# A change to a kernel

A Trainium2 kernel in raw Bass. Each change is traced through the code before it is run; then its result is given, and at the end why.

## The inputs

From the reference program:

~~~python
D_MODEL = 1024
BATCH = 1
SEQ = 512
DEPTH = 1
DEC_BATCH = 8
DEC_SEQ = 4
PAST_LEN = 512
PAGE_SIZE = 128
HEAD_DIM = 64
HEADS_PER_GROUP = 8
GROUP_WINDOWS = (128, 512, 2048)
GROUP_DILATIONS = (1, 4, 16)
N_GROUPS = 3
ATTN_HEADS = N_GROUPS * HEADS_PER_GROUP
ATTN_WIDTH = ATTN_HEADS * HEAD_DIM
ATTN_OUT_WIDTH = HEADS_PER_GROUP * HEAD_DIM
ROPE_THETA = 10000.0
CONV_DIM = D_MODEL
CONV_WIDTH = 31
N_BRANCHES = 2
IN_COLS = 3 * ATTN_WIDTH + 2 * CONV_DIM + N_BRANCHES * D_MODEL
PEER_HEADS = 8
N_KEYS = 128
N_EXPERTS = N_KEYS * N_KEYS
PEER_TOPK = 16
PEER_QDIM = 256
PEER_HALF = PEER_QDIM // 2
PEER_BLOCK = 256
RMS_EPS = 1e-6
LN_EPS = 1e-5
kernel_name = 'conformer_dilated_peer_hybrid_step'
F32 = jnp.float32
_drawn_inputs = setup_inputs
def setup_inputs(seed: int = 0) -> dict:
    key = jax.random.key(seed)
    ks = jax.random.split(key, 24)
    def nrm(k, shape, scale):
        return jax.random.normal(k, shape, F32) * scale
    lens = [min(w, PAST_LEN) for w in GROUP_WINDOWS]
    return {
        'x_prompt': nrm(ks[0], (BATCH, SEQ, D_MODEL), 1.0),
        'x_sample': nrm(ks[1], (DEC_BATCH, DEC_SEQ, D_MODEL), 1.0),
        'cache_kv_g1': nrm(ks[2], (DEPTH, DEC_BATCH, lens[0], 2, HEADS_PER_GROUP, HEAD_DIM), 1.0),
        'cache_kv_g2': nrm(ks[3], (DEPTH, DEC_BATCH, lens[1], 2, HEADS_PER_GROUP, HEAD_DIM), 1.0),
        'cache_kv_g3': nrm(ks[4], (DEPTH, DEC_BATCH, lens[2], 2, HEADS_PER_GROUP, HEAD_DIM), 1.0),
        'state_conv': nrm(ks[5], (DEPTH, DEC_BATCH, CONV_WIDTH - 1, CONV_DIM), 0.5),
        'norm1_w': 1.0 + nrm(ks[6], (DEPTH, D_MODEL), 0.02),
        'w_in': nrm(ks[7], (DEPTH, D_MODEL, IN_COLS), D_MODEL ** -0.5),
        'q_norm_w': 1.0 + nrm(ks[8], (DEPTH, HEAD_DIM), 0.02),
        'k_norm_w': 1.0 + nrm(ks[9], (DEPTH, HEAD_DIM), 0.02),
        'conv_w': nrm(ks[10], (DEPTH, CONV_WIDTH, CONV_DIM), CONV_WIDTH ** -0.5),
        'conv_b': nrm(ks[11], (DEPTH, CONV_DIM), 0.02),
        'conv_ln_g': 1.0 + nrm(ks[12], (DEPTH, CONV_DIM), 0.02),
        'conv_ln_b': nrm(ks[13], (DEPTH, CONV_DIM), 0.02),
        'w_conv_proj': nrm(ks[14], (DEPTH, CONV_DIM, D_MODEL), CONV_DIM ** -0.5),
        'w_attn_proj': nrm(ks[15], (DEPTH, ATTN_OUT_WIDTH, D_MODEL), ATTN_OUT_WIDTH ** -0.5),
        'w_out': nrm(ks[16], (DEPTH, D_MODEL, D_MODEL), D_MODEL ** -0.5),
        'norm2_w': 1.0 + nrm(ks[17], (DEPTH, D_MODEL), 0.02),
        'w_peer_q': nrm(ks[18], (DEPTH, D_MODEL, PEER_HEADS * PEER_QDIM), D_MODEL ** -0.5),
        'peer_sub_keys': nrm(ks[19], (DEPTH, PEER_HEADS, 2, N_KEYS, PEER_HALF), PEER_HALF ** -0.5),
        'expert_u': nrm(ks[20], (DEPTH, N_EXPERTS, D_MODEL), D_MODEL ** -0.5),
        'expert_v': nrm(ks[21], (DEPTH, N_EXPERTS, D_MODEL), PEER_HEADS ** -0.5),
    }
def setup_inputs(seed=0):
    import zlib
    import numpy as np
    out = dict(_drawn_inputs(seed))
    spreads = {}
    factors = {'q_norm_w': 19.938,
     'k_norm_w': 3.663,
     'conv_ln_g': 7.74,
     'conv_ln_b': 12.724,
     'norm2_w': 8.834}
    for name, (base, spread) in spreads.items():
        noise = np.random.default_rng([zlib.crc32(name.encode()), seed]).standard_normal(out[name].shape)
        drawn = base * np.exp(spread * noise) if base else spread * noise
        out[name] = __import__('jax').numpy.asarray(drawn.astype(out[name].dtype))
    for name, factor in factors.items():
        out[name] = (out[name] * factor).astype(out[name].dtype)
    return out
~~~

## The kernel

This version passes the check below. Parts that the changes do not touch are left out, as marked.

~~~python
from contextlib import ExitStack
import numpy as np
import concourse.bass as bass
from concourse import mybir
F32 = mybir.dt.float32
U32 = mybir.dt.uint32
ALU = mybir.AluOpType
ACT = mybir.ActivationFunctionType
AX = mybir.AxisListType.X
P = 128
D = 1024
DC = D // P
SEQ = 512
NT = SEQ // P
NB, NS = 8, 4
# ... lines 16 to 18 left out
HD, HG, NG = 64, 8, 3
# ... lines 20 to 23 left out
TAPS = 31
PAD = TAPS - 1
KEYS, TOPK, PH, HALF = 128, 16, 8, 128
# ... lines 27 to 31 left out
QUAD = 4
SUB = P // QUAD
# ... lines 34 to 53 left out
    for at in range(3):
# ... lines 55 to 89 left out
def blocks_of(t):
    return [b for _, some in rounds(t) for b in some]
def runs(some):
    out = []
    for at, (g, u) in enumerate(some):
        if out and out[-1][1] == g and out[-1][2] + out[-1][3] == u:
            out[-1][3] += 1
        else:
            out.append([at, g, u, 1])
# ... lines 99 to 102 left out
PH_OF = {t: p for p, some in enumerate(PAIRS) for t in some}
# ... lines 104 to 106 left out
STEP_TILES = (0, 1, NT, 2, 3)
J_ORDER = {0: (0, 1, 2, 3), 1: (0, 1, 2, 3), NT: (0,), 2: (2, 3, 1, 0), 3: (2, 3, 1, 0)}
PER_HEAD = TOPK // QUAD
def all_steps():
    return [(t, h, j, s) for t in STEP_TILES for h in range(PH) for j in J_ORDER[t] for s in range(PER_HEAD)]
ST = all_steps()
STEPS = len(ST)
BASE = {t: ST.index((t, 0, J_ORDER[t][0], 0)) for t in STEP_TILES}
LAST_OF = {(t, j): BASE[t] + len(J_ORDER[t]) * PER_HEAD * (PH - 1) + PER_HEAD * n + PER_HEAD - 1 for t in STEP_TILES for n, j in enumerate(J_ORDER[t])}
def finishes():
    out = []
    for t in STEP_TILES:
        for b in (0, 1):
            ends = [LAST_OF[t, j] for j in J_ORDER[t] if j // 2 == b]
            if ends:
                out.append((max(ends), t, b))
    return sorted(out)
FIN = finishes()
def copies_made():
    out = {}
    for n, (t, j) in enumerate((t, j) for t in PAIRS[1] for j in J_ORDER[t]):
        out.setdefault(max(slot_before(t, j) + 4, BASE[2] - LAG + 4 + 2 * n), []).append((n, t, j))
    return out
FIN_NO = {(t, b): f for f, (_, t, b) in enumerate(FIN)}
def fin_before(t, b):
    of = [f for f, (_, u, c) in enumerate(FIN) if c == b and STEP_TILES.index(u) < STEP_TILES.index(t)]
    return of[-1] if of else None
def slot_before(t, j):
    of = [u for u in STEP_TILES[:STEP_TILES.index(t)] if j in J_ORDER[u]]
    return LAST_OF[of[-1], j] if of else None
DVE_COST = {"G": 0.45, "q1": 0.55, "q2": 1.15, "q3": 1.45, "S": 0.65, "M": 1.6, "E": 0.5, "LM": 2.8, "LN": 2.6, "a": 1.4, "c": 0.7, "w": 0.7, "N1": 1.3}
PE_SHARE = 0.55, 0.45
RING = 6
GROUPS = 8
USW = 2 * P + 28
LEAD_V, LEAD_A = 2, 1
LAG = 16
MADE = copies_made()
MADE_NO = {(t, j): n for some in MADE.values() for n, t, j in some}
MM = {"glu": 8, "qkv": 8, "gate": 8, "cp": 8, "ap": 4, "wo": 8, "wq": 8}
PE_COST = {"XT": 1.4, "U": 0.8, "W": 0.8, "C": 5.2, "Q": 1.1, "S": 1.2, "T": 1.4, "O": 3.0, "H": 0.4, "L1": 4.0, "L2": 4.0, "MT": 1.4, "HT": 1.4, "QT": 1.4, "SC": 2.0,
           "DS": 9.0, "DN": 4.0, "DT": 1.4, "DV": 12.0, "DH": 3.0, "ND": 0.5}
RANK = ("mm", "X0", "X1", "XT", "G", "U", "W", "B", "q1", "v", "g", "q3", "q2", "c", "a", "w", "LM", "LV", "Q", "E", "CE", "P", "O", "C", "H", "M", "T", "S", "L1", "LS", "L2", "LN", "LA",
        "MT", "N0", "ND", "NP", "N1", "HT", "k", "SC", "QT", "DS", "DN", "DM", "DT", "DV", "DE", "DH", "uo", "ko", "vo", "hs", "ro", "so", "hl", "kv", "ul")
ORDER = {k: n for n, k in enumerate(RANK)}
def plan():
    units, tasks = [], {}
    def put(tick, task):
        tasks.setdefault(int(tick), []).append(task)
    now, ends = 0, {}
    def use(t, kind, *rest):
        nonlocal now
        n, u = MM[kind], (kind, t, *rest)
        some = [(0, n)] if t == NT else [(k, k + 2) for k in range(0, n, 2)]
        for k in some:
            put(now, ("mm", u, *k))
            now += 1
        ends[u] = now - 1
        return now - 1
    def each(p, kind, *rest):
        units.append((kind, p, *rest))
        for t in PAIRS[p]:
            yield t, use(t, kind, *rest)
# ... lines 170 to 174 left out
    for p in range(2):
        if p == 0:
            for n, t in enumerate(PAIRS[0]):
# ... lines 178 to 266 left out
        for j in range(2):
            for t, e in each(p, "wo", j):
# ... lines 269 to 276 left out
                put(e + 3 + s, ("N1", t))
# ... lines 278 to 281 left out
        for j in range(4):
            for t, e in each(p, "wq", j):
                put(e + 1, ("k", t, j))
                put(e + 2, ("QT", t, j))
                put(e + 4, ("SC", t, j))
# ... lines 287 to 296 left out
    return units, [sorted(tasks.get(n, []), key=lambda v: ORDER[v[0]]) for n in range(now)], ends
UNITS, TICKS, ENDS = plan()
UNIT_NO = {s: u for u, s in enumerate(UNITS)}
def in_order(*names):
    return [v for tick in TICKS for v in tick if v[0] in names]
USES = [v[1] for v in in_order("mm") if v[2] == 0]
USE_NO = {u: n for n, u in enumerate(USES)}
NTH = {v: n for name in {v[0] for tick in TICKS for v in tick} for n, v in enumerate(in_order(name))}
XS = [v[1] for v in in_order("M")]
XN = {x: n for n, x in enumerate(XS)}
GLU = [v[1:] for v in in_order("G")]
QK = [v[1:] for v in in_order("q1")]
QK_NO = {s: e for e, s in enumerate(QK)}
def unit_of(u):
    return UNIT_NO[(u[0], PH_OF[u[1]], *u[2:])]
def last_use(n):
    s = UNITS[n]
    return USE_NO[(s[0], PAIRS[s[1]][-1], *s[2:])]
def tick_phase(n):
    return 0 if n < ENDS[0] else 1
START = ENDS["wq", 0, 0] + 8
def pe_cost(v):
    if v[0] == "mm":
        if v[1][1] == NT:
            return 2.2
        return {"qkv": 0.7}.get(v[1][0], 0.89) * (v[3] - v[2])
    return PE_COST.get(v[0], 0.0)
def step_marks():
    cost = np.array([sum(map(pe_cost, tick)) + 0.1 for tick in TICKS])
    marks = [0] * len(TICKS)
    early = np.cumsum(cost[START + 7:ENDS[0]])
    for n in range(START + 7, ENDS[0]):
# ... lines 329 to 336 stand in the diff
    return QUAD if t == NT else 1
def item_list():
    out = []
    for t in STEP_TILES:
        for h in range(0, PH, heads_at_once(t)):
            at = 40 + 16 * h if t == NT else BASE[t] - 16 + 16 * h
            out.append((-1 if (t, h) == (0, 0) else at, t, h))
    return sorted(out)
ITEMS = item_list()
ITEM_NO = {(t, h + k): q for q, (_, t, h) in enumerate(ITEMS) for k in range(heads_at_once(t))}
SCORE_LOADS = np.cumsum([0 if q == 0 else heads_at_once(t) for q, (_, t, _) in enumerate(ITEMS)])
PIECES = 7
PARTS = {}
for _q, (_at, _t, _h) in enumerate(ITEMS):
    for _p in range(PIECES):
        if _at >= 0:
            PARTS.setdefault(_at + _p, []).append((_q, _p))
SCORES_AT = {ITEMS[q - 1][0] + 3 if q > 2 and (t, h) != (2, 0) else max(at - 3, 0): q for q, (at, t, h) in enumerate(ITEMS) if at >= 0}
def place_picks():
    tail = {}
    for q, (at, _, _) in enumerate(ITEMS):
        n = START if q == 0 else next((n for n in range(START, len(TICKS)) if MARK[n] + LEAD_V > at + PIECES - 1), len(TICKS)) + 2
        if n < len(TICKS):
            TICKS[n].append(("P", q))
            TICKS[n].sort(key=lambda v: ORDER[v[0]])
# ... lines 362 to 368 left out
class Uses:
    def __init__(self, keys, readers, banks=1):
        self.no = {k: n for n, k in enumerate(keys)}
# ... lines 372 to 375 left out
        for r in readers:
            seen[r] += 1
            self.count.append(seen[r])
    def bank(self, key):
        return self.no[key] % self.banks
    def freed(self, key):
        n = self.no[key]
        return self.by[n], self.count[n]
# ... lines 384 to 412 left out
    return Uses(USES, [z_reader(s) for s in USES], 2), Uses(sk, sr, 2), Uses(tk, [READ_BY_A] * len(tk)), Uses(ok, [READ_BY_V] * len(ok))
ZB, SB, TB, OB = bank_uses()
# ... lines 415 to 446 left out
        at = {}
# ... lines 448 to 459 left out
def program(nc, a, sc):
    with ExitStack() as ctx:
# ... lines 462 to 472 left out
        rep = sb("rep", [P, 4, D])
# ... lines 474 to 504 left out
        x1s, h2s = kvr[:, 0:2 * D].rearrange("p (a d) -> p a d", a=2), kvr[:, 2 * D:4 * D].rearrange("p (a d) -> p a d", a=2)
# ... lines 506 to 564 left out
        zb = [ps("z0"), ps("z1")]
        sbk = [ps("s0"), ps("s1")]
        tpb, ob = ps("t"), ps("o")
# ... lines 568 to 575 left out
        z_ready, z_free = sem("z_ready"), [sem("z_free_v"), sem("z_free_a")]
        s_ready, s_free = sem("s_ready"), [sem("s_free_v"), sem("s_free_a")]
        tp_ready, tp_free = sem("tp_ready"), sem("tp_free")
        o_ready, o_free = sem("o_ready"), sem("o_free")
# ... lines 580 to 587 left out
        mix_ready, n_sq, n_rs, h2_ready, row_out, drow_out = sem("mix_ready"), sem("n_sq"), sem("n_rs"), sem("h2_ready"), sems("row_out", 2), sem("drow_out")
# ... lines 589 to 595 left out
        dot_ready, gel_ready, by_ready, fold_ready = sem("dot_ready"), sem("gel_ready"), sem("by_ready"), sem("fold_ready")
        v_used, y_ready = sem("v_used"), sem("y_ready")
        rep_made, rep_ready = sem("rep_made"), sem("rep_ready")
        def buffer(u):
            return wts[:, u % 2, 0:UNIT_WIDTH[UNITS[u][0]]]
        def own_rows(j):
            return ident[:, SUB * j:SUB * (j + 1)]
        def o_last(p, hp):
            return max(OB.no["O", HG * t + 2 * hp + 1] for t in PAIRS[p] if t != NT) + 1
        def o_phase(p):
            return max(OB.no["O", x] for x in XS if PH_OF[pair(x)[0]] == p) + 1
        def out_last(table, p, hp):
            return max(table[t, hp] for t in PAIRS[p] if (t, hp) in table)
        def freed(eng, pool, by_sems, key):
            by, n = pool.freed(key)
            eng.wait_ge(by_sems[by], n)
# ... lines 612 to 625 left out
        def _(eng):
# ... lines 627 to 633 left out
            def kv_rows(g, w, t, hp):
                if t == NT:
                    return a[f"kv{g}s"][0].rearrange("b s w h e -> (b s) w (h e)")[:, w, P * hp:P * (hp + 1)]
                lo = 0 if g == 0 else P * t
# ... lines 638 to 659 left out
            def load_rep(t, j):
                before = slot_before(t, j)
                if before is not None:
                    eng.wait_ge(dot_ready, before + 1)
# ... lines 664 to 667 left out
                for r in range(QUAD):
                    eng.dma_start(rep[SUB * r:SUB * (r + 1), j, :], sc["h2"][P * t + SUB * j:P * t + SUB * (j + 1), :]).then_inc(rep_in[j], 16)
# ... lines 670 to 673 left out
            def load_residual(f):
# ... lines 675 to 683 left out
                for c in range(QUAD):
                    eng.dma_start(xg[SUB * c:SUB * (c + 1), f % 2, 0:n, :], rows[:, :, 256 * c:256 * (c + 1)]).then_inc(xg_in[f % 2], 16)
            def store(f):
# ... lines 687 to 690 left out
                for c in range(QUAD):
                    eng.dma_start(rows[:, :, 256 * c:256 * (c + 1)], xg[SUB * c:SUB * (c + 1), f % 2, 0:n, :]).then_inc(y_out[f % 2], 16)
# ... lines 693 to 723 left out
            for n, tick in enumerate(TICKS):
# ... lines 725 to 731 left out
                for p in range(2):
                    if n == ENDS["late", p]:
                        eng.wait_ge(o_free, o_phase(p))
# ... lines 735 to 741 left out
                        if p == 0:
                            eng.dma_start(pt[:, D:D + 2 * P], a["taps"]).then_inc(taps_in, 16)
                            for j in range(2):
                                eng.wait_ge(ub_out[j], max(UB_OUT[i] for i, (t, _) in enumerate(GLU) if i % 2 == j and PH_OF[t] == 0))
# ... lines 746 to 751 left out
                if n == ENDS["cp", NT, 1]:
                    eng.wait_ge(conv_v, DC * TAPS)
                    for c in range(QUAD):
                        row = slice(SUB * c, SUB * (c + 1))
                        eng.dma_start(x1d[row, :].rearrange("p (h x) -> p h x", h=2), xs.rearrange("t (h c x) -> t c h x", h=2, c=QUAD)[:, c]).then_inc(dlate_in, 16)
                        eng.dma_start(w2d[row, :].rearrange("p (h x) -> p h x", h=2),
                                      a["norm2_w"].rearrange("o (h c x) -> o c h x", h=2, c=QUAD)[:, c].to_broadcast([SUB, 2, P])).then_inc(dlate_in, 16)
                for v in tick:
                    if v[0] == "uo":
# ... lines 761 to 763 left out
                        if t == 1:
                            eng.dma_start(sc["uh"][:, 2 * P * c:2 * P * (c + 1)], ub[P - SUB:P, i % 2, :]).then_inc(ub_out[i % 2], 16)
                        elif t < NT:
                            eng.dma_start(a["conv_p"][0, 0][:, 2 * P * c:2 * P * (c + 1)], ub[P - PAD:P, i % 2, :]).then_inc(ub_out[i % 2], 16)
                        else:
                            for r in range(QUAD):
                                lo = 2 * P * c + 64 * r
                                eng.dma_start(a["conv_s"][0][:, PAD - NS:PAD, lo:lo + 64], ub[SUB * r:SUB * (r + 1), i % 2, 0:64]).then_inc(ub_out[i % 2], 16)
# ... lines 772 to 806 left out
                    elif v[0] == "ro":
                        t = v[1]
                        eng.wait_ge(h2_ready, NTH["N1", t] + 1)
# ... lines 810 to 815 left out
                        elif t in PAIRS[0]:
                            eng.dma_start(sc["h2"][P * t:P * (t + 1), :], h2s[:, t % 2, :]).then_inc(row_out[t % 2], 16)
# ... lines 818 to 853 left out
        def _(eng):
            links = [0]
            def link(ins):
                links[0] += 1
                ins.then_inc(chain_p, 1)
# ... lines 859 to 863 left out
            def conv_sample(last):
                out = feat("y", NT).rearrange("p c (b s) -> p c b s", s=NS)
                for tap in range(taps[0], last):
                    w = cw[:, :, tap:tap + 1].unsqueeze(3).to_broadcast([P, DC, NB, NS])
                    win = uS[:, :, :, tap:tap + NS]
                    if tap == 0:
                        eng.wait_ge(tp_free, TB.no["U", NT, 3] + 1)
                        link(eng.tensor_tensor(out, win, w, ALU.mult))
                        ins = eng.tensor_tensor(out, out, cb.unsqueeze(2).unsqueeze(3).to_broadcast([P, DC, NB, NS]), ALU.add)
                    else:
                        link(eng.tensor_tensor(dtm, win, w, ALU.mult))
                        ins = eng.tensor_tensor(out, out, dtm, ALU.add)
                    ins.then_inc(conv_d, 1)
# ... lines 877 to 896 left out
            for n, tick in enumerate(TICKS):
                if n >= START:
                    steps_upto(MARK[n - 1] + RING)
                for v in tick:
                    if v[0] == "X0":
                        t = v[1]
                        m = tile_rows(t)
                        eng.wait_ge(xsq, NTH[v] + 1)
# ... lines 905 to 911 left out
                    elif v[0] == "N0" and v[1] != NT:
                        eng.wait_ge(n_sq, NTH[v] + 1)
# ... lines 914 to 920 left out
        def _(eng):
# ... lines 922 to 924 left out
            def use_begins(u):
# ... lines 926 to 931 left out
                elif u == ("cp", t, 0):
                    eng.wait_ge(act_ready, NTH["LA", NT if t == NT else PH_OF[t]] + 1)
# ... lines 934 to 962 left out
            def scores(x, r):
# ... lines 964 to 974 left out
                for at, g, u, c in runs(rounds(t)[r][1]):
                    for w in range(2):
                        lo = HD * w
                        mm = eng.matmul(banks[w][:, P * at:P * (at + c)], qT[lo:lo + HD, hp % 2, t % 2, g, :], kT[lo:lo + HD, hp % 2, g, P * u:P * (u + c)], start=True, stop=True)
                mm.then_inc(s_ready, 2)
            def weigh(x):
                t, hp, w = pair(x)
                some = blocks_of(t)
# ... lines 983 to 1022 left out
            def sample_weigh(bt, half):
                if half == 0:
                    bank_free(eng, OB, [o_free, o_free], ("DV", bt))
                    eng.wait_ge(tp_free, TB.no["DT", bt, 1] + 1)
                    freed(eng, ZB, z_free, ("qkv", NT, HP - 1, 2))
                for b4 in range(4):
                    eng.wait_ge(k_in[b4], 16 * (4 * bt + 2 + half + 1))
                for x in range(3 * half, 4 * half + 3):
                    for b4 in range(4):
# ... lines 1032 to 1035 left out
                        mm = eng.matmul(ob[SMP * b4:SMP * (b4 + 1), :], of, rows, start=(x == 0), stop=(x == 6))
# ... lines 1037 to 1040 left out
            def shift(c, k):
# ... lines 1042 to 1047 left out
                for t in PAIRS[1]:
                    freed(eng, ZB, z_free, ("glu", t, c))
                eng.wait_ge(uh_in[c % 2], 16 * (c // 2 + 1))
                ch = slice(SUB * k, SUB * (k + 1))
                for q in range(QUAD):
                    to = bank[SUB * q:SUB * (q + 1), :]
                    eng.matmul(to[:, 0:SUB - 1 - q], last_u[c % 2][:, ch], cst[0:SUB, C_ID + 1 + q:C_ID + SUB], start=True, stop=True)
                for i, t in enumerate(PAIRS[1]):
                    for q in range(QUAD):
                        lo = SUB - 1 - q + P * i
                        mm = eng.matmul(bank[SUB * q:SUB * (q + 1), lo:lo + P], ub[:, NTH["G", t, c] % 2, ch], ident, start=True, stop=True)
                mm.then_inc(s_ready if k % 2 else tp_ready, 1)
            def convolve(c, m):
                bank_free(eng, OB, [o_free, o_free], ("C", c, m))
                eng.wait_ge(diag_ready, 2 * c + m + 1)
                eng.wait_ge(tp_free, TB.no["W", c, 4 * m + 2] + 1)
                freed(eng, SB, s_free, ("W", c, 4 * m + 3))
                for g in range(GROUPS):
                    for k in range(QUAD):
                        mm = eng.matmul(ob[SUB * k:SUB * (k + 1), 0:2 * P], diag[m][:, k, g, :], shifted[:, 4 * m + k, 4 * g:4 * g + 2 * P],
                                        start=(g == 0), stop=(g == GROUPS - 1))
                mm.then_inc(o_ready, 1)
            def spread(q):
                bank_free(eng, OB, [o_free, o_free], ("P", q))
                eng.wait_ge(ig_ready, q + 1)
                for r in range(QUAD):
                    by = igm[:, :, :, PER_HEAD * r:PER_HEAD * (r + 1)].rearrange("p j w s -> p (j w) s")
                    to = ob[SUB * r:SUB * (r + 1), 0:2 * PER_HEAD * QUAD].rearrange("p (x s) -> p x s", s=PER_HEAD)
                    mm = eng.matmul(to, cst[:, C_FOLD:C_FOLD + SUB], by, start=True, stop=True)
                mm.then_inc(o_ready, 1)
            def copy_rows(n, t, j):
                if n:
                    eng.wait_ge(rep_ready, n)
                else:
                    eng.wait_ge(h2_ready, NTH["N1", 3] + 1)
                    for u in USES[-2:]:
                        freed(eng, ZB, z_free, u)
                for q in range(2):
                    for c in range(QUAD):
                        mm = eng.matmul(zb[q][SUB * c:SUB * (c + 1), :], own_rows(j), h2s[:, t % 2, 512 * q:512 * (q + 1)], start=True, stop=True)
                mm.then_inc(rep_made, 1)
            done = [0]
            def steps_upto(last):
                for i in range(done[0], last):
                    if i in TAIL_PICKS:
                        spread(TAIL_PICKS[i])
                    for made in MADE.get(i, ()):
                        copy_rows(*made)
                    t, h, j, s = ST[i]
                    b, col = j // 2, 256 * (j % 2)
                    if h == 0 and s == 0 and J_ORDER[t].index(j) % 2 == 0:
                        f = fin_before(t, b)
                        if f is not None:
                            eng.wait_ge(y_ready, f + 1)
                        eng.matmul(acc[b][:, :], zeros, cst[:, 0:512], start=True, stop=False)
                        if t in PAIRS[1]:
                            eng.wait_ge(h2_ready, NTH["N1", t] + 1)
                            for k in (2 * b, 2 * b + 1):
                                for c in range(QUAD):
                                    eng.matmul(acc[b][SUB * c:SUB * (c + 1), 256 * (k % 2):256 * (k % 2) + 256], own_rows(k), x1s[:, t % 2, 256 * c:256 * (c + 1)], start=False, stop=False)
                    eng.wait_ge(fold_ready, i + 1)
                    for c in range(QUAD):
                        mm = eng.matmul(acc[b][SUB * c:SUB * (c + 1), col:col + 256], fold[:, i % 4, :], ring[:, i % RING, D + 256 * c:D + 256 * (c + 1)],
# ... lines 1111 to 1114 left out
            for n, tick in enumerate(TICKS):
                if n == ENDS["glu", 0, 3]:
                    eng.wait_ge(rest_in, 16)
                for v in tick:
                    if v[0] == "mm":
                        multiply(*v[1:])
                    elif v[0] == "XT":
# ... lines 1122 to 1125 left out
                        eng.wait_ge(h_ready, NTH["X1", t] + 1)
# ... lines 1127 to 1129 left out
                    elif v[0] == "U":
                        t, c = v[1:]
                        i = NTH["G", t, c]
                        turn(v)
                        freed(eng, ZB, z_free, ("glu", t, c))
                        if t == NT:
                            for r in range(QUAD):
                                lo = 64 * (r % 2)
                                mm = eng.matmul(tpb[lo:lo + 64, P * (r // 2):P * (r // 2) + SMP], ub[:, i % 2, 0:64], ident[:, SMP * r:SMP * (r + 1)], start=True, stop=True)
# ... lines 1139 to 1172 left out
                    elif v[0] == "H":
                        turn(v)
                        eng.wait_ge(o_free, OB.no["O", v[1]] + 1)
# ... lines 1176 to 1187 left out
                    elif v[0] == "L2":
# ... lines 1189 to 1191 left out
                        eng.wait_ge(q_ready, NTH["LS", k] + 1)
# ... lines 1193 to 1195 left out
                    elif v[0] == "MT":
                        t, half = v[1:]
                        turn(v)
                        eng.wait_ge(mix_ready, NTH["a", t, half] + 1)
# ... lines 1200 to 1205 left out
                    elif v[0] == "ND":
                        turn(v)
                        eng.wait_ge(n_sq, NTH["N0", NT] + 1)
# ... lines 1209 to 1211 left out
                    elif v[0] == "HT":
                        t, q = v[1:]
                        turn(v)
                        eng.wait_ge(h2_ready, NTH["N1", t] + 1)
# ... lines 1216 to 1221 left out
                    elif v[0] == "QT":
                        t, j = v[1:]
                        turn(v)
                        freed(eng, ZB, z_free, ("wq", t, j))
# ... lines 1226 to 1231 left out
                    elif v[0] == "SC":
# ... lines 1233 to 1257 left out
        @block.scalar
        def _(eng):
            def head_exp(q):
                m = P
                eng.wait_ge(top_ready, q + 1)
                eng.activation(ex[0:m, :], cv[0:m, :], ACT.Exp, bias=nmx[0:m, :], accum_out=exs[0:m, 0:1]).then_inc(ex_ready, 1)
            done = [0]
            def steps_upto(last):
                for i in range(done[0], min(last, STEPS)):
                    t, h, j, s = ST[i]
                    if j == J_ORDER[t][0] and s == 0:
                        eng.wait_ge(pick_ready, ITEM_NO[t, h] + 1)
                    if i >= 2:
                        eng.wait_ge(fold_ready, i - 1)
                    eng.activation(by_pick[:, i % 2, :], cst[:, C_FOLD:C_FOLD + SUB], ACT.Copy, scale=picks(i, 1)).then_inc(by_ready, 1)
                    eng.wait_ge(dot_ready, i + 1)
                    if i >= 4:
                        eng.wait_ge(v_used, i - 3)
                    eng.activation(gel[:, i % 4:i % 4 + 1], dots[:, i % 4:i % 4 + 1], ACT.Gelu).then_inc(gel_ready, 1)
                    eng.wait_ge(gel_ready, i + 1)
                    eng.wait_ge(by_ready, i + 1)
                    eng.activation(fold[:, i % 4, :], by_pick[:, i % 2, :], ACT.Copy, scale=gel[:, i % 4:i % 4 + 1]).then_inc(fold_ready, 1)
                    for n, u, k in MADE.get(i, ()):
                        eng.wait_ge(rep_made, n + 1)
                        eng.wait_ge(dot_ready, slot_before(u, k) + 1)
                        for w in range(2):
                            ins = eng.activation(rep[:, k, 512 * w:512 * (w + 1)], zb[w][:, :], ACT.Copy)
                        ins.then_inc(rep_ready, 1)
                    for q, p in PARTS.get(i, ()):
                        if p == 4:
                            head_exp(q)
                done[0] = max(done[0], last)
            def turned(key, to, of, **kw):
                eng.wait_ge(tp_ready, TB.no[key] + 1)
                eng.activation(to, of, ACT.Copy, **kw).then_inc(tp_free, 1)
            def four(w, m):
                return tpb[:, 0:P * w].rearrange("p (c t) -> p c t", c=w)[:, :, 0:m]
            for n, tick in enumerate(TICKS):
                if n == ENDS["glu", 0, 3]:
                    eng.wait_ge(rest_in, 16)
                for v in tick:
                    if v[0] == "X0":
                        t = v[1]
                        if t == NT:
                            eng.wait_ge(xd_in, 16)
                        else:
                            eng.wait_ge(x_in[t % 2], 16 * (t // 2 + 1))
                        if NTH[v]:
                            eng.wait_ge(h_ready, NTH[v])
                        if t == 2:
                            eng.wait_ge(h2_ready, 2)
                        m, rows = tile_rows(t), xd if t == NT else xt[:, t % 2, :]
                        eng.activation(junk[0:m, :], rows, ACT.Square, accum_out=xss[0:m, 0, 0:1]).then_inc(xsq, 1)
                    elif v[0] == "XT":
# ... lines 1312 to 1318 left out
                        for j in range(4):
                            c = 4 * q + j
                            ins = eng.activation(feat("h", t)[:, c, :], tpb[:, P * j:P * j + m], ACT.Copy, scale=n1[:, c:c + 1])
                        ins.then_inc(tp_free, 1)
                    elif v[0] == "G":
                        t, c = v[1:]
                        u, i = USE_NO["glu", t, c], NTH[v]
# ... lines 1326 to 1336 left out
                        eng.activation(ub[:, i % 2, 0:w], zb[u % 2][:, w:2 * w], ACT.Sigmoid).then_inc(sg_ready, 1)
                    elif v[0] == "U":
# ... lines 1339 to 1342 left out
                        else:
                            lo = PAD + P * (t % 2)
                            turned(v, uT[:, 2 * c:2 * c + 2, lo:lo + P], four(2, P))
                    elif v[0] == "W":
# ... lines 1347 to 1349 left out
                        elif c:
                            eng.wait_ge(o_ready, OB.no["C", c - 1, k // 4] + 1)
                        if k % 2:
                            eng.wait_ge(s_ready, SB.no[v] + 1)
                            eng.activation(shifted[:, k, :], sbk[SB.bank(v)][:, 0:USW], ACT.Copy).then_inc(s_free[READ_BY_A], 1)
                        else:
                            turned(v, shifted[:, k, :], tpb[:, 0:USW])
                    elif v[0] == "q1":
# ... lines 1358 to 1368 left out
                        if t in PAIRS[1] and e % 2:
                            eng.wait_ge(o_ready, OB.no["C", 3, 0] + 1)
                        if e == 1:
                            eng.wait_ge(z_free[READ_BY_A], ZB.freed(("qkv", *QK[0]))[1])
                        of = raw(v)[0:m, 0:w]
                        eng.activation(of, zb[u % 2][0:m, 0:w], ACT.Copy).then_inc(z_free[READ_BY_A], 1)
# ... lines 1375 to 1378 left out
                    elif v[0] == "v":
# ... lines 1380 to 1382 left out
                        if t == NT:
                            eng.activation(vn[0:NG * SMP, P * hp:P * (hp + 1)], zb[u % 2][0:NG * SMP, 0:P], ACT.Copy).then_inc(z_free[READ_BY_A], 1)
# ... lines 1385 to 1394 left out
                        eng.activation(vv[:, hp % 2, t, :], zb[u % 2][:, 0:QW], ACT.Copy).then_inc(z_free[READ_BY_A], 1)
                    elif v[0] == "Q":
                        t, hp, ty = v[1:]
                        if t == NT:
                            src = tpb[:, 0:NG * SMP]
                            if ty == 0:
                                eng.wait_ge(qz_ready, 1)
                                eng.wait_ge(tp_ready, TB.no[v] + 1)
                                for w in range(2):
                                    lo = HD * w
                                    ins = eng.activation(qz[lo:lo + HD, :, :, hp, NS * w:NS * (w + 1)], src[lo:lo + HD, :].rearrange("p (g b s) -> p g b s", g=NG, s=NS), ACT.Copy)
                                ins.then_inc(tp_free, 1)
# ... lines 1407 to 1418 left out
                    elif v[0] == "M":
# ... lines 1420 to 1423 left out
                        if y >= 4:
                            eng.wait_ge(o_free, OB.no["O", XS[y - 4]] + 1)
                        eng.activation(s_sb[:, y % 2, 0:w], s_sb[:, y % 2, 0:w], ACT.Exp, scale=-1.0, bias=low[:, y % 2, last:last + 1], accum_out=den[:, y % 4:y % 4 + 1]).then_inc(e_ready, 1)
                    elif v[0] == "T":
                        x, q = v[1:]
                        w = P * min(4, len(blocks_of(pair(x)[0])) - 4 * q)
                        if XN[x] and q == 0:
                            eng.wait_ge(o_ready, OB.no["O", XS[XN[x] - 1]] + 1)
# ... lines 1432 to 1435 left out
                    elif v[0] == "g":
# ... lines 1437 to 1448 left out
                        elif q == 3:
                            eng.wait_ge(o_ready, o_phase(p))
                        eng.activation(gates(t, q), zb[u % 2][:, 0:P if t == NT else 512], ACT.Sigmoid).then_inc(z_free[READ_BY_A], 1)
                    elif v[0] == "LS":
                        k = v[1]
                        eng.wait_ge(d_ready, NTH["LM", k] + 1)
                        if k != NT:
                            eng.wait_ge(o_ready, o_phase(k))
# ... lines 1457 to 1465 left out
                    elif v[0] == "LA":
                        k = v[1]
                        eng.wait_ge(yn_ready, NTH[v] + 1)
                        y = conv_out(k)
                        for c in range(DC):
                            ins = eng.activation(y[:, c, :], y[:, c, :], ACT.Silu, scale=lng[:, c:c + 1], bias=lnb[:, c:c + 1])
                        ins.then_inc(act_ready, 1)
# ... lines 1473 to 1479 left out
                    elif v[0] == "N0":
                        t = v[1]
                        freed(eng, ZB, z_free, ("wo", t, 1))
                        if NTH[v]:
                            eng.wait_ge(h2_ready, NTH[v])
# ... lines 1485 to 1494 left out
                    elif v[0] == "k":
# ... lines 1496 to 1498 left out
                        if t == NT:
                            eng.activation(qsd, zb[u % 2][:, 0:P], ACT.Copy).then_inc(z_free[READ_BY_A], 1)
                        else:
                            eng.activation(qs[:, k_at[t, j] % 2, :], zb[u % 2][:, :], ACT.Copy).then_inc(z_free[READ_BY_A], 1)
                    elif v[0] == "QT":
                        t, j = v[1:]
                        if j:
                            eng.wait_ge(s_ready, SB.no["SC", t, j - 1] + 1)
# ... lines 1507 to 1510 left out
                    elif v[0] == "SC":
                        t, j = v[1:]
                        eng.wait_ge(s_ready, SB.no[v] + 1)
                        if PH_OF[t]:
                            eng.wait_ge(o_ready, o_phase(1))
                            eng.wait_ge(r_ready, len(QK))
                            eng.activation(kept_scores(t)[:, 512 * j:512 * (j + 1)], sbk[SB.bank(v)][:, :], ACT.Copy).then_inc(s_free[READ_BY_A], 1)
# ... lines 1518 to 1523 left out
                        eng.activation(sco[0:m, i % 2, :], sbk[SB.bank(v)][0:m, :], ACT.Copy).then_inc(s_free[READ_BY_A], 1)
# ... lines 1525 to 1528 left out
                    elif v[0] == "DT":
                        bt, q = v[1:]
                        if q == 0:
                            eng.wait_ge(conv_d, TAPS)
                            if bt:
                                eng.wait_ge(o_ready, OB.no["DV", 0] + 1)
                            turned(v, ptd[:, 0:4, :], four(4, P))
                        else:
                            eng.wait_ge(tp_ready, TB.no[v] + 1)
                            eng.activation(ptd[:, 4:6, :], four(2, P), ACT.Copy)
                            eng.activation(ptd[0:NG * SMP, 6, :], tpb[0:NG * SMP, 2 * P:3 * P], ACT.Copy).then_inc(tp_free, 1)
# ... lines 1540 to 1548 left out
        def _(eng):
            count = [0]
            def link(ins):
                count[0] += 1
                ins.then_inc(chain, 1)
                eng.wait_ge(chain, count[0])
            def signal(ins, s, n):
                ins.then_inc(s, 1)
                eng.wait_ge(s, n)
            def rotary_tables():
                eng.wait_ge(rope_in, 48)
                for w in range(2):
                    lo, hi = (qTs[:, HD * w + x:HD * w + x + 32].unsqueeze(1).to_broadcast([P, NT + 1, 32]) for x in (0, 32))
# ... lines 1562 to 1566 left out
            def conv_upto(p, last):
                for step in range(conv_done[p], last):
                    unit, rest = step // (2 * TAPS), step % (2 * TAPS)
# ... lines 1570 to 1576 left out
                    if tap:
                        eng.wait_ge(conv_v, step - 1)
                        ins = eng.scalar_tensor_tensor(out=out, in0=src, scalar=cw[:, c, tap:tap + 1], in1=out, op0=ALU.mult, op1=ALU.add)
                    else:
                        ins = eng.tensor_scalar(out, src, cw[:, c, 0:1], cb[:, c:c + 1], ALU.mult, ALU.add)
                    ins.then_inc(conv_v, 1)
# ... lines 1583 to 1603 left out
            def half_search(q, p):
                m, of = scores_of(q, p)
                ins = top16(tv[0:m, p, :], ti[0:m, p, :], of[0:m, KEYS * p:KEYS * (p + 1)])
# ... lines 1607 to 1610 left out
            def candidates(q, p):
# ... lines 1612 to 1620 left out
                if q:
                    eng.wait_ge(o_ready, OB.no["P", q - 1] + 1)
# ... lines 1623 to 1645 left out
            def place(q):
                _, t, h = ITEMS[q]
                eng.wait_ge(o_ready, OB.no["P", q] + 1)
# ... lines 1649 to 1654 left out
                eng.sem_inc(o_free, 1)
# ... lines 1656 to 1677 left out
            def steps_upto(last):
                for i in range(done[0], min(last, STEPS)):
                    t, h, j, s = ST[i]
                    if h == 0 and s == 0:
                        if t in PAIRS[1]:
                            eng.wait_ge(rep_ready, MADE_NO[t, j] + 1)
# ... lines 1684 to 1689 left out
                    eng.tensor_tensor_reduce(u, u, rep[:, j, :], 1.0, 0.0, ALU.mult, ALU.add, dots[:, i % 4:i % 4 + 1]).then_inc(dot_ready, 1)
# ... lines 1691 to 1697 left out
            for n, tick in enumerate(TICKS):
                if n == ENDS["glu", 0, 3]:
                    eng.wait_ge(rest_in, 16)
                for v in tick:
                    if v[0] == "X1":
                        t = v[1]
                        m, rows = tile_rows(t), xd if t == NT else xt[:, t % 2, :]
                        eng.wait_ge(xrs, NTH[v] + 1)
# ... lines 1706 to 1710 left out
                    elif v[0] == "B":
# ... lines 1712 to 1716 left out
                        else:
                            eng.wait_ge(o_ready, OB.no["C", c - 1, m] + 1)
# ... lines 1719 to 1722 left out
                    elif v[0] == "CE":
                        c, m = v[1:]
                        j = 2 * c + m
                        eng.wait_ge(o_ready, OB.no["C", c, m] + 1)
# ... lines 1727 to 1729 left out
                        eng.sem_inc(o_free, 1)
# ... lines 1731 to 1766 left out
                    elif v[0] == "S":
                        x, r = v[1:]
                        t, y = pair(x)[0], XN[x]
                        first, some = rounds(t)[r]
# ... lines 1771 to 1780 left out
                    elif v[0] == "E":
                        x = v[1]
                        w, y = pair(x)[2], XN[x]
                        eng.wait_ge(o_ready, OB.no["O", x] + 1)
# ... lines 1785 to 1788 left out
                        eng.tensor_scalar(ho[:, HD * w:HD * (w + 1)], ob[:, 0:HD], one, None, ALU.mult).then_inc(o_free, 1)
                    elif v[0] == "LM":
# ... lines 1791 to 1793 left out
                        for j in range(2):
                            if k == 1 or k == NT:
                                eng.wait_ge(ub_out[j], max(UB_OUT[i] for i, (t, _) in enumerate(GLU) if i % 2 == j and (t == NT or k == 1)))
# ... lines 1797 to 1804 left out
                    elif v[0] == "LN":
                        k = v[1]
                        m = width(k)
                        eng.wait_ge(std_ready, NTH[v] + 1)
                        link(eng.reciprocal(stat[:, 1, 0:m], stat[:, 1, 0:m]))
                        y = conv_out(k)
                        eng.wait_ge(q_ready, NTH[v] + 1)
# ... lines 1812 to 1827 left out
                    elif v[0] == "w":
# ... lines 1829 to 1837 left out
                        eng.tensor_tensor(half, half, zb[u % 2][:, 0:w], ALU.add).then_inc(z_free[READ_BY_V], 1)
                    elif v[0] == "N1":
                        t = v[1]
                        eng.wait_ge(n_rs, NTH[v] + 1)
                        to, of, by = (h2d, x1d, w2d) if t == NT else (h2s[:, t % 2, :], x1s[:, t % 2, :], w2)
                        eng.scalar_tensor_tensor(out=to, in0=of, scalar=xss[:, 1, 1:2], in1=by, op0=ALU.mult, op1=ALU.mult).then_inc(h2_ready, 1)
# ... lines 1844 to 1863 left out
                    elif v[0] == "DE":
                        bt = v[1]
                        eng.wait_ge(o_ready, OB.no["DV", bt] + 1)
# ... lines 1867 to 1872 left out
                        eng.sem_inc(o_free, 1)
# ... lines 1874 to 1934 left out
~~~

## The check

Each version is built for the chip and then run in the instruction-level simulator with its race detector on. The run must end, and the outputs must be finite and agree with the reference within bounds. A version can fail by a data race, a semaphore race, a deadlock, NaN or inf, wrong values, a read of memory that it has not written, or a refusal by the build. The simulator fills memory that was never written with NaN and refuses most reads of bytes that still belong to an earlier tile.

## Change 1, to the kernel above

~~~diff
--- before.py
+++ after.py
@@ -329,8 +329,9 @@
         marks[n] = min(16, int(early[n - START - 7] / 3.2))
     lo, hi = marks[ENDS[0] - 1], BASE[2] - LAG
     rest = np.cumsum(cost[ENDS[0]:])
+    kept = next(n for n, some in enumerate(TICKS) if ("SC", 2, 0) in some) + 1
     for n in range(ENDS[0], len(TICKS)):
-        marks[n] = lo + int((hi - lo) * rest[n - ENDS[0]] / rest[-1] + 1e-9)
+        marks[n] = lo + int((hi - lo) * rest[n - ENDS[0]] / rest[kept - ENDS[0]] + 1e-9)
     return marks
 MARK = step_marks()
 def heads_at_once(t):
~~~

### Trace

1. The diff has one hunk, in `step_marks`.
   - It adds `kept`, one past the index of the first tick holding `("SC", 2, 0)`.
   - The divisor `rest[-1]` becomes `rest[kept - ENDS[0]]`.
   - Only MARK from ENDS[0] onward changes. Through it move the step positions on SyncE, gpsimd, PE, ScalarE and VectorE, and `place_picks`. No buffer, bank or shape changes.

2. Old range of MARK. The constants are J_ORDER lengths 4, 4, 1, 4, 4, PH = 8 and PER_HEAD = 4.
   - Tile 0 takes 128 steps, tile 1 takes 128 and NT takes 32, so BASE[2] = 288 and hi = 288 - 16 = 272.
   - lo is at most 16, by `min(16, ...)`.
   - Formerly the last tick gave lo + (hi - lo) = 272, the maximum. Now 272 falls at tick `kept`, and later ticks exceed it because `rest` is a growing cumsum.

3. Is `kept` a valid index? `for t, e in each(p, "wq", j)` with `put(e + 4, ("SC", t, j))` places SC(2,0) four ticks after the last multiply of ("wq", 2, 0). A tile other than NT takes four ticks per wq use (8 chunks by twos). So SC(2,0) shares the tick of the last multiply of ("wq", 3, 0). Six uses, j = 1..3 for tiles 2 and 3, still follow, or 24 ticks. The index exists and lies well before the end.

4. How far does MARK rise after `kept`? Each of the 24 ticks costs at least 0.89 * 2 + 0.1 = 1.88, so about 45. The QT (1.4) and SC (2.0) tasks raise that to roughly 60.
   - Phase 1 up to `kept` holds about 200 multiply ticks (glu 32, qkv 96, gate 32, cp 16, ap 8, wo 16, wq 8), some 355, plus attention and convolution tasks. A total near 700 to 900 is an estimate, since part of `plan` is left out.
   - 256 steps over that length gives a rise of roughly 15 to 22. A rise of only 5 would need over 2000 of cost, far above anything the listed tasks add up to.
   - So MARK passes 277 several uses before the final wq multiply.

5. Which work sits at those steps? `copies_made` uses `max(slot_before(t, j) + 4, BASE[2] - LAG + 4 + 2 * n)`. For n = 0, t = 2, j = 2: slot_before is LAST_OF[1, 2] = 128 + 112 + 8 + 3 = 251, giving max(255, 276) = 276. The next copies are at 278, 280 and 282. Under the old marks none of these fell inside the ticks, as MARK stopped at 272.

6. What does PE do at i = 276? `for made in MADE.get(i, ()): copy_rows(*made)`, with n = 0. It waits `h2_ready` for N1 of tile 3, which precedes the later wq uses and can be met. Then `for u in USES[-2:]: freed(eng, ZB, z_free, u)`.
   - USES is ordered by first multiply, so its last entries are the final uses of the z banks, ending at ("wq", 3, 3).
   - The z_free count for that use rises only after ScalarE's "k" task copies `zb[u % 2]`, which needs the multiplies of that use.
   - Those multiplies are issued by PE itself, in later ticks.

7. Can PE go past the wait? Waits sit in PE's own instruction stream, and the Trainium skill's architecture page gives each engine one stream with its own program counter. The later `multiply(...)` is behind the blocked wait. ScalarE cannot free a bank whose product never arrives. PE's per-tick call of `steps_upto` is among the left-out lines; gpsimd's printed one is `steps_upto(MARK[n - 1] + RING)`, and `place_picks` counts on `MARK[n] + LEAD_V`. A call tied to MARK at any such offset still reaches 277 before the last tick.

8. Are the scores for item (2, 0) in time? It starts at step 272, the mark reached at `kept`, just after SC(2,0). Heads 0 and 1 presumably come from j = 0, so the diff covers scores. It does not cover the z banks that the copies borrow.

9. Would something fail sooner? Between lo and 272 the steps only move earlier by under a tenth, and ring, rep and fold reuse keep their count waits (`dot_ready`, `fold_ready`, `v_used`). Tile 0, 1 and NT items keep their step numbers. No unguarded access shows in the printed lines.

10. The first fault to be met is the self-wait on PE at step 276: a copy placed among the ticks waits for the freeing of z uses that PE has yet to issue. It holds on every schedule, so a deadlock is forecast.

Verdict before the run: it deadlocks (chance of passing: 6 in 100).

### Result

The version deadlocked.

~~~text
DeadlockException: Deadlock detected!
simulate(): machine quiescent with 7 timeline(s) still parked — deadlock:
  Core 0: PE waits for ACT, ACT waits for PE.
  Core 0: PE is stuck at I-9518 (EventSemaphore, just before kernel.py:1088): z_free_a (Sem113) is 95 and must be >= 99. ACT I-14811 (Activation, kernel.py:1503) would add 1, but comes 37 instructions after I-14757, where ACT is stuck; 4 more instructions would add to it.
  Core 0: ACT is stuck at I-14757 (EventSemaphore, just before kernel.py:1285): rep_made (Sem202) is 0 and must be >= 1. PE I-9526 (Matmult, kernel.py:1088) would add 1, but comes 8 instructions after I-9518, where PE is stuck; 7 more instructions would add to it.
  Core 0: SP is stuck at I-674 (DMACopy, kernel.py:634): z_ready (Sem111) is 145 and must be >= 146. PE I-9540 (Matmult, kernel.py:955) would add 1, but comes 20 instructions after I-9518, where PE is stuck; 4 more instructions would add to it.
  Core 0: DVE is stuck at I-21081 (Reciprocal, kernel.py:1644): ex_ready (Sem180) is 18 and must be >= 19. ACT I-14761 (Activation, kernel.py:1264) would add 1, but comes 4 instructions after I-14757, where ACT is stuck; 15 more instructions would add to it.
  Core 0: PL is stuck at I-2192 (RegisterMove, just before kernel.py:893): v_used (Sem200) is 276 and must be >= 277. PE I-9531 (Matmult, kernel.py:1111) would add 1, but comes 12 instructions after I-9518, where PE is stuck; 267 more instructions would add to it.
~~~

## Trying a fix

Steps 6, 7 and 10 found this fault: PE at I-9518 needs `z_free_a` 99, has 95, and the adding copy, ACT I-14811, sits behind ACT's wait for `rep_made`. The repair must cap MARK at `hi`, 272, as before, so step 276 follows every tick; the earlier arrival at `kept` stays.

~~~diff
--- before.py
+++ after.py
@@ -332,5 +332,5 @@
     kept = next(n for n, some in enumerate(TICKS) if ("SC", 2, 0) in some) + 1
     for n in range(ENDS[0], len(TICKS)):
-        marks[n] = lo + int((hi - lo) * rest[n - ENDS[0]] / rest[kept - ENDS[0]] + 1e-9)
+        marks[n] = min(hi, lo + int((hi - lo) * rest[n - ENDS[0]] / rest[kept - ENDS[0]] + 1e-9))
     return marks
 MARK = step_marks()
~~~

Marks up to `kept` equal those of the failing version, whose engines passed step 272; later ones stay at 272, so the first copy, at 276, comes after the last multiply. `place_picks` again leaves item (2, 0) to the tail. VectorE may run steps 272 and 273, and gpsimd up to 277, beside the remaining wq ticks. A left-out buffer shared there is the risk, a small one, since those scores are already kept. Chance of passing: 88 in 100.

The patched version passed the check.

The pass confirms that, with MARK capped at `hi`, PE's wait for the borrowed z banks at step 276 can be met; the patched version was not run on a chip. The patch cures the fault and gives up step progress in the ticks after `kept`. "The repair must cap MARK" is too strong: moving the copies or their banks could serve too. That VectorE runs to step 273 inside the ticks, and that PE's first copy comes after its last multiply, rest on left-out calls of `steps_upto`.

## Why change 1 failed

The deciding rule is in the code: a wait cannot stand ahead of the same engine's instructions that it depends on. A chip would hang as well (not run): the Trainium skill's page on debugging hangs names unsatisfiable semaphore waits as a cause. In the passing kernel MARK ended at 272, which likely kept the first copy behind every tick.

The trace in hindsight. Steps 5 to 7 decided it.

Step 5 is false in "282"; 278 and 280 are right. The fourth copy is j = 0, whose slot tile NT used last: LAST_OF[NT, 0] = 256 + 28 + 3 = 287, so it falls at 291. The finding does not depend on it.

Step 7 left open PE's unseen call of `steps_upto`, and step 4 estimated the rise in MARK. The first result settles that PE reached step 276 with five uses outstanding; it does not measure the whole rise. Step 8's "presumably" about heads 0 and 1 was a guess. The patched version keeps the mark of 272 at `kept` and passes, which agrees with that guess without isolating it. The trace did not see that ScalarE also parks on `rep_made` ahead of its own z copies.

To carry over. When a change shifts a schedule that interleaves two instruction streams on one engine, list the waits of both streams whose order against the other stream changes. For each, check that every instruction of the same engine on which the awaited count depends, directly or through another engine, is issued before the wait; "last use" counts are one case.
